# Moving the SiLU of the DeltaNet output gate z from the output-norm stage into the projection drain

A Trainium2 kernel in raw Bass, reviewed for correctness before it was run.

## The reference

~~~python
import math, functools
import jax, jax.numpy as jnp
from jax import lax
import numpy as np
D_MODEL = 1024
BATCH = 1
SEQ = 1024
DEPTH = 1
DEC_BATCH = 8
DEC_SEQ = 8
PAST_LEN = 8192
PAGE_SIZE = 128
H_A = 4
DK_A = 128
DV_A = 128
CONV_A = 4
CHUNK_A = 64
H_B = 4
DH_B = 128
H_IDX = 8
D_IDX = 64
TOPK_MAX = 256
Q_BLOCK = 128
N_BUCKETS = 32
MAX_DIST = 2048
D_FF = 2816
CONV_F = 3
EPS = 1e-6
QKV_A = H_A * (2 * DK_A + DV_A)
IN_SIZES = (QKV_A, H_A, H_A, H_A * DV_A, 3 * H_B * DH_B, H_IDX * D_IDX, D_IDX, H_IDX, D_MODEL, D_MODEL)
IN_TOTAL = sum(IN_SIZES)
kernel_name = 'hybrid_deltanet_dsa_convffn_step'
def rms_norm(x, g):
    xf = x.astype(jnp.float32)
    y = xf * lax.rsqrt(jnp.mean(xf * xf, axis=-1, keepdims=True) + EPS)
    return (y * g.astype(jnp.float32)).astype(x.dtype)
def l2_normalize(x):
    xf = x.astype(jnp.float32)
    return (xf * lax.rsqrt(jnp.sum(xf * xf, axis=-1, keepdims=True) + EPS)).astype(x.dtype)
def split_cols(h):
    parts, start = [], 0
    for size in IN_SIZES:
        parts.append(h[..., start:start + size])
        start += size
    return parts
def causal_dwconv(x, buf, w):
    width, t = w.shape[0], x.shape[1]
    xp = jnp.concatenate([buf.astype(x.dtype), x], axis=1)
    out = xp[:, 0:t] * w[0]
    for j in range(1, width):
        out = out + xp[:, j:j + t] * w[j]
    return out, xp[:, t:]
def gated_delta_rule(q, k, v, g, beta, s0):
    f32 = jnp.float32
    b, t, h, dk = q.shape
    dv = v.shape[-1]
    c = math.gcd(t, CHUNK_A)
    n = t // c
    def blocks(a):
        a = a.astype(f32).reshape((b, n, c, h) + a.shape[3:])
        return jnp.moveaxis(a, 3, 2).swapaxes(0, 1)
    qc, kc, vc, gc, bc = blocks(q), blocks(k), blocks(v), blocks(g), blocks(beta)
    gcum = jnp.cumsum(gc, axis=-1)
    tril = jnp.tril(jnp.ones((c, c), bool))
    strict = jnp.tril(jnp.ones((c, c), bool), -1)
    gamma = jnp.exp(jnp.where(tril, gcum[..., :, None] - gcum[..., None, :], -jnp.inf))
    kb = kc * bc[..., None]
    a_mat = jnp.where(strict, jnp.einsum('nbhid,nbhjd->nbhij', kb, kc) * gamma, 0.0)
    rhs = jnp.concatenate([kb * jnp.exp(gcum)[..., None], vc * bc[..., None]], axis=-1)
    sol = lax.linalg.triangular_solve(jnp.eye(c, dtype=f32) + a_mat, rhs,
                                      left_side=True, lower=True, unit_diagonal=True)
    w_mat, u_mat = sol[..., :dk], sol[..., dk:]
    attn = jnp.where(tril, jnp.einsum('nbhid,nbhjd->nbhij', qc, kc) * gamma, 0.0)
    g_last = gcum[..., -1]
    q_dec = qc * jnp.exp(gcum)[..., None]
    k_dec = kc * jnp.exp(g_last[..., None] - gcum)[..., None]
    def step(s, xs):
        w_c, u_c, q_c, attn_c, k_c, gl = xs
        v_new = u_c - jnp.einsum('bhcd,bhde->bhce', w_c, s)
        o = jnp.einsum('bhcd,bhde->bhce', q_c, s) + jnp.einsum('bhij,bhje->bhie', attn_c, v_new)
        s = s * jnp.exp(gl)[..., None, None] + jnp.einsum('bhcd,bhce->bhde', k_c, v_new)
        return s, o
    s_fin, o = lax.scan(step, s0.astype(f32), (w_mat, u_mat, q_dec, attn, k_dec, g_last))
    o = jnp.moveaxis(o.swapaxes(0, 1), 2, 3).reshape(b, t, h, dv)
    return o.astype(q.dtype), s_fin.astype(s0.dtype)
def rel_bucket(dist):
    nd = jnp.maximum(dist, 0)
    max_exact = N_BUCKETS // 2
    nf = jnp.maximum(nd, max_exact).astype(jnp.float32)
    large = max_exact + (jnp.log(nf / max_exact) / math.log(MAX_DIST / max_exact)
                         * (N_BUCKETS - max_exact)).astype(jnp.int32)
    large = jnp.minimum(large, N_BUCKETS - 1)
    return jnp.where(nd < max_exact, nd, large)
def dsa_attend(q, q_idx, w_idx, q_pos, k_idx_keys, gather_kv, rel_bias):
    f32 = jnp.float32
    n_keys = k_idx_keys.shape[1]
    top_k = min(TOPK_MAX, n_keys // 4)
    key_pos = jnp.arange(n_keys, dtype=jnp.int32)
    dots = jnp.einsum('bthd,bsd->bths', q_idx, k_idx_keys) * (D_IDX ** -0.5)
    score = jnp.einsum('bths,bth->bts', jax.nn.relu(dots), w_idx).astype(f32)
    admissible = key_pos[None, :] <= q_pos[:, None]
    score = jnp.where(admissible[None], score, -jnp.inf)
    _, idx = lax.top_k(score, top_k)
    k_sel, v_sel = gather_kv(idx)
    dist = q_pos[None, :, None] - idx
    bias = jnp.moveaxis(rel_bias[rel_bucket(dist)], 3, 2)
    logits = jnp.einsum('bthd,btkhd->bthk', q, k_sel).astype(f32) * (DH_B ** -0.5) + bias.astype(f32)
    logits = jnp.where((dist >= 0)[:, :, None, :], logits, -jnp.inf)
    p = jax.nn.softmax(logits, axis=-1)
    return jnp.einsum('bthk,btkhd->bthd', p.astype(v_sel.dtype), v_sel)
def prompt_attention(qb, kb, vb, q_idx, k_idx, w_idx, rel_bias):
    b, t = qb.shape[:2]
    nb = t // Q_BLOCK
    bidx = jnp.arange(b)[:, None, None]
    def gather(idx):
        return kb[bidx, idx], vb[bidx, idx]
    def to_blocks(a):
        return jnp.moveaxis(a.reshape((b, nb, Q_BLOCK) + a.shape[2:]), 1, 0)
    def one_block(xs):
        q_blk, qi_blk, wi_blk, i = xs
        q_pos = i * Q_BLOCK + jnp.arange(Q_BLOCK, dtype=jnp.int32)
        return dsa_attend(q_blk, qi_blk, wi_blk, q_pos, k_idx, gather, rel_bias)
    out = lax.map(one_block, (to_blocks(qb), to_blocks(q_idx), to_blocks(w_idx), jnp.arange(nb, dtype=jnp.int32)))
    return jnp.moveaxis(out, 0, 1).reshape(b, t, H_B, DH_B)
def sample_attention(qb, kb, vb, q_idx, k_idx, w_idx, cache_k, cache_v, cache_idx_k, page_table, layer, rel_bias):
    b, t = qb.shape[:2]
    past = page_table.shape[1] * PAGE_SIZE
    k_idx_past = cache_idx_k[layer, page_table].reshape(b, past, D_IDX)
    k_idx_keys = jnp.concatenate([k_idx_past.astype(k_idx.dtype), k_idx], axis=1)
    bidx = jnp.arange(b)[:, None, None]
    def gather(idx):
        in_past = (idx < past)[..., None, None]
        pidx = jnp.minimum(idx, past - 1)
        phys = page_table[bidx, pidx // PAGE_SIZE]
        off = pidx % PAGE_SIZE
        nidx = jnp.clip(idx - past, 0, t - 1)
        k_sel = jnp.where(in_past, cache_k[layer, phys, off].astype(kb.dtype), kb[bidx, nidx])
        v_sel = jnp.where(in_past, cache_v[layer, phys, off].astype(vb.dtype), vb[bidx, nidx])
        return k_sel, v_sel
    q_pos = past + jnp.arange(t, dtype=jnp.int32)
    return dsa_attend(qb, q_idx, w_idx, q_pos, k_idx_keys, gather, rel_bias)
def decoder_layer(x, conv_a_buf, rec_a, ffn_buf, attend, w_in, conv_a_w, a_log, dt_bias, norm_a_g,
                  w_proj_a, w_proj_b, w_out, norm1_g, norm2_g, w_up, conv_f_w, conv_f_b, w_down):
    f32 = jnp.float32
    b, t, _ = x.shape
    xn = rms_norm(x, norm1_g)
    (qkv_a, beta_raw, a_raw, z_a, qkv_b, q_idx, k_idx, w_idx, gate_a, gate_b) = split_cols(xn @ w_in)
    conv_qkv, conv_a_new = causal_dwconv(qkv_a, conv_a_buf, conv_a_w)
    conv_qkv = jax.nn.silu(conv_qkv)
    hk = H_A * DK_A
    qa = l2_normalize(conv_qkv[..., :hk].reshape(b, t, H_A, DK_A)) * (DK_A ** -0.5)
    ka = l2_normalize(conv_qkv[..., hk:2 * hk].reshape(b, t, H_A, DK_A))
    va = conv_qkv[..., 2 * hk:].reshape(b, t, H_A, DV_A)
    beta = jax.nn.sigmoid(beta_raw)
    g = -jnp.exp(a_log.astype(f32)) * jax.nn.softplus(a_raw.astype(f32) + dt_bias.astype(f32))
    o_a, rec_a_new = gated_delta_rule(qa, ka, va, g, beta, rec_a)
    o_a = rms_norm(o_a, norm_a_g) * jax.nn.silu(z_a.reshape(b, t, H_A, DV_A))
    hb = H_B * DH_B
    qb = qkv_b[..., :hb].reshape(b, t, H_B, DH_B)
    kb = qkv_b[..., hb:2 * hb].reshape(b, t, H_B, DH_B)
    vb = qkv_b[..., 2 * hb:].reshape(b, t, H_B, DH_B)
    o_b = attend(qb, kb, vb, q_idx.reshape(b, t, H_IDX, D_IDX), k_idx, w_idx * (H_IDX ** -0.5))
    merged = (jax.nn.sigmoid(gate_a) * (o_a.reshape(b, t, -1) @ w_proj_a)
              + jax.nn.sigmoid(gate_b) * (o_b.reshape(b, t, -1) @ w_proj_b))
    x = x + merged @ w_out
    up, ffn_new = causal_dwconv(rms_norm(x, norm2_g) @ w_up, ffn_buf, conv_f_w)
    gate_f, val_f = jnp.split(up + conv_f_b, 2, axis=-1)
    x = x + (jax.nn.silu(gate_f) * val_f) @ w_down
    return x, (kb, vb, k_idx, conv_a_new, rec_a_new, ffn_new)
def setup_inputs(seed: int = 0) -> dict:
    key = jax.random.key(seed)
    ks = jax.random.split(key, 32)
    f32 = jnp.float32
    n_pages = PAST_LEN // PAGE_SIZE
    n_used = DEC_BATCH * n_pages
    n_pool = n_used + n_used // 4
    def nrm(k, shape, scale):
        return jax.random.normal(k, shape, f32) * scale
    page_table = jax.random.permutation(ks[0], n_pool)[:n_used].reshape(DEC_BATCH, n_pages).astype(jnp.int32)
    dt = jnp.exp(jax.random.uniform(ks[13], (DEPTH, H_A), f32, math.log(1e-3), math.log(1e-1)))
    return {
        'x_prompt': nrm(ks[1], (BATCH, SEQ, D_MODEL), 1.0),
        'x_sample': nrm(ks[2], (DEC_BATCH, DEC_SEQ, D_MODEL), 1.0),
        'cache_k': nrm(ks[3], (DEPTH, n_pool, PAGE_SIZE, H_B, DH_B), 1.0),
        'cache_v': nrm(ks[4], (DEPTH, n_pool, PAGE_SIZE, H_B, DH_B), 1.0),
        'cache_idx_k': nrm(ks[5], (DEPTH, n_pool, PAGE_SIZE, D_IDX), 1.0),
        'state_a_conv': nrm(ks[6], (DEPTH, DEC_BATCH, CONV_A - 1, QKV_A), 1.0),
        'state_a_rec': nrm(ks[7], (DEPTH, DEC_BATCH, H_A, DK_A, DV_A), 0.1),
        'state_ffn_conv': nrm(ks[8], (DEPTH, DEC_BATCH, CONV_F - 1, 2 * D_FF), 1.0),
        'page_table': page_table,
        'w_in': nrm(ks[9], (DEPTH, D_MODEL, IN_TOTAL), D_MODEL ** -0.5),
        'conv_a_w': nrm(ks[10], (DEPTH, CONV_A, QKV_A), CONV_A ** -0.5),
        'a_log': jnp.log(jax.random.uniform(ks[11], (DEPTH, H_A), f32, 1.0, 16.0)),
        'dt_bias': dt + jnp.log(-jnp.expm1(-dt)),
        'norm_a_g': 1.0 + nrm(ks[12], (DEPTH, DV_A), 0.02),
        'w_proj_a': nrm(ks[14], (DEPTH, H_A * DV_A, D_MODEL), (H_A * DV_A) ** -0.5),
        'w_proj_b': nrm(ks[15], (DEPTH, H_B * DH_B, D_MODEL), (H_B * DH_B) ** -0.5),
        'w_out': nrm(ks[16], (DEPTH, D_MODEL, D_MODEL), D_MODEL ** -0.5),
        'rel_bias': nrm(ks[17], (N_BUCKETS, H_B), 0.5),
        'norm1_g': 1.0 + nrm(ks[18], (DEPTH, D_MODEL), 0.02),
        'norm2_g': 1.0 + nrm(ks[19], (DEPTH, D_MODEL), 0.02),
        'w_up': nrm(ks[20], (DEPTH, D_MODEL, 2 * D_FF), D_MODEL ** -0.5),
        'conv_f_w': nrm(ks[21], (DEPTH, CONV_F, 2 * D_FF), CONV_F ** -0.5),
        'conv_f_b': nrm(ks[22], (DEPTH, 2 * D_FF), 0.02),
        'w_down': nrm(ks[23], (DEPTH, D_FF, D_MODEL), D_FF ** -0.5),
        'final_g': 1.0 + nrm(ks[24], (D_MODEL,), 0.02),
    }
def reference(x_prompt, x_sample, cache_k, cache_v, cache_idx_k, state_a_conv, state_a_rec, state_ffn_conv,
              page_table, w_in, conv_a_w, a_log, dt_bias, norm_a_g, w_proj_a, w_proj_b, w_out, rel_bias,
              norm1_g, norm2_g, w_up, conv_f_w, conv_f_b, w_down, final_g):
    bp = x_prompt.shape[0]
    dtp = x_prompt.dtype
    attend_prompt = functools.partial(prompt_attention, rel_bias=rel_bias)
    xp, xs = x_prompt, x_sample
    new_p, new_s = [], []
    for l in range(DEPTH):
        lw = (w_in[l], conv_a_w[l], a_log[l], dt_bias[l], norm_a_g[l], w_proj_a[l], w_proj_b[l], w_out[l],
              norm1_g[l], norm2_g[l], w_up[l], conv_f_w[l], conv_f_b[l], w_down[l])
        attend_sample = functools.partial(sample_attention, cache_k=cache_k, cache_v=cache_v,
                                          cache_idx_k=cache_idx_k, page_table=page_table, layer=l,
                                          rel_bias=rel_bias)
        xp, st_p = decoder_layer(xp, jnp.zeros((bp, CONV_A - 1, QKV_A), dtp),
                                 jnp.zeros((bp, H_A, DK_A, DV_A), dtp),
                                 jnp.zeros((bp, CONV_F - 1, 2 * D_FF), dtp), attend_prompt, *lw)
        new_p.append(st_p)
        xs, st_s = decoder_layer(xs, state_a_conv[l], state_a_rec[l], state_ffn_conv[l], attend_sample, *lw)
        new_s.append(st_s)
    y_prompt = rms_norm(xp, final_g)
    y_sample = rms_norm(xs, final_g)
    k_p, v_p, kidx_p, conv_a_p, rec_a_p, ffn_conv_p = [jnp.stack(a) for a in zip(*new_p)]
    k_s, v_s, kidx_s, conv_a_s, rec_a_s, ffn_conv_s = [jnp.stack(a) for a in zip(*new_s)]
    return (y_prompt, y_sample, k_p, v_p, kidx_p, conv_a_p, rec_a_p, ffn_conv_p,
            k_s, v_s, kidx_s, conv_a_s, rec_a_s, ffn_conv_s)
_drawn_inputs = setup_inputs
def setup_inputs(seed=0):
    import zlib
    import numpy as np
    out = dict(_drawn_inputs(seed))
    spreads = {}
    factors = {'norm_a_g': 8.0, 'norm2_g': 2.807, 'conv_f_b': 4.082, 'final_g': 8.119, 'rel_bias': 3.41}
    for name, (base, spread) in spreads.items():
        noise = np.random.default_rng([zlib.crc32(name.encode()), seed]).standard_normal(out[name].shape)
        drawn = base * np.exp(spread * noise) if base else spread * noise
        out[name] = __import__('jax').numpy.asarray(drawn.astype(out[name].dtype))
    for name, factor in factors.items():
        out[name] = (out[name] * factor).astype(out[name].dtype)
    return out
~~~

## The kernel before

This version passed the check below.

Parts that the change does not touch are left out, as marked.

~~~python
from contextlib import ExitStack
import numpy as np
import concourse.bass as bass
from concourse import mybir
F32 = mybir.dt.float32
F32R = mybir.dt.float32r
BF16 = mybir.dt.bfloat16
I32 = mybir.dt.int32
U32 = mybir.dt.uint32
ALU = mybir.AluOpType
ACT = mybir.ActivationFunctionType
AX = mybir.AxisListType
P = 128
DM, SEQ, DEC_B, DEC_T = 1024, 1024, 8, 8
NS = DEC_B * DEC_T
T = SEQ + NS
KD = DM // P
H, DH = 4, 128
HI, DI = 8, 64
PAST, PAGE = 8192, 128
N_PAGES = PAST // PAGE
TOPK = 256
NT = SEQ // P
FF = 2816
FC = FF // P
EPS = 1e-6
N_BUCKETS, MAX_DIST = 32, 2048
CK_ROWS = 640 * PAGE
CI_ROWS = 640 * 8
ARENA = 53000
NEG, MARK = -1e30, -3e38
OUT = -2.0 ** 100
TINY = 2.0 ** -126
BITS = 31
FAR = 1e6
TOKENS = [(0, 512), (512, 512), (1024, NS)]
THIRD = 364
THIRDS = [(0, THIRD, 0), (THIRD, THIRD, 512), (2 * THIRD, T - 2 * THIRD, 1024)]
A_CH = 3 * H
PR_Z, PR_Q, PR_K, PR_GA, PR_GB, PR_N = 12, 16, 20, 24, 32, 40
REV = SEQ + P
VEC = {}
# ... lines 43 to 49 left out
N_VEC = _vec_columns()
CONSTS = ["IDN", "ONES", "UP", "UPS", "ST", "STS", "BLK", "CAU", "NEW", "L0", "L1", "L2", "L3", "L4", "L5", "L6",
          "THR", "BEQ", "IOT"]
C_AT = {n: i * P for i, n in enumerate(CONSTS)}
N_CONST = len(CONSTS) * P
BASE = N_CONST + N_VEC + 160 + 3 * 80 + 2304 + 2 * P + DEC_T + 512 + KD * T
# ... lines 56 to 103 left out
def program(nc, a, o, s):
    with ExitStack() as ctx:
        def sb(name, n, dt=F32, parts=P):
            return ctx.enter_context(nc.sbuf_tensor(name, [parts, n], dt))
        def lasting(name):
            return ctx.enter_context(nc.semaphore(name))
        phase = []
        def sem(name):
            phase.append(nc.alloc_semaphore(name))
            return phase[-1]
        def end_phase():
# ... lines 115 to 117 left out
            phase.clear()
        def sems(name, n):
            return [sem(f"{name}{k}") for k in range(n)]
        base = sb("base", BASE)
        early = ctx.enter_context(ExitStack())
        rest = early.enter_context(nc.sbuf_tensor("rest", [P, ARENA - BASE], F32))
        psum = ctx.enter_context(nc.psum_tensor("psum", [P, 4096], F32))
# ... lines 125 to 128 left out
        PP = [psum[:, 0:1536], psum[:, 1536:3072]]
        BK = [psum[:, k * 512:(k + 1) * 512] for k in range(8)]
# ... lines 131 to 156 left out
        XN = at(take(KD * T), KD * T).rearrange("p (k t) -> p k t", t=T)
        qi = take(4 * T)
        QI = at(qi, 4 * T).rearrange("p (c t) -> p c t", t=T)
        KI = at(take(T), T)
        CW = SEQ + 3
        CI = [at(qi + b * CW, CW) for b in range(3)]
        SQ = [at(qi + 3 * CW + b * SEQ, SEQ) for b in range(2)]
# ... lines 164 to 166 left out
        WB = [at(w, 4096).rearrange("p (k n) -> p k n", n=512) for w in (wb, wb2)]
        WIX = at(wb2, KD * 640).rearrange("p (k n) -> p k n", n=640)
        WSM = at(take(KD * 16), KD * 16).rearrange("p (k n) -> p k n", n=16)
        stg = take(4 * T)
        STG = [at(stg + b * T, T) for b in range(4)]
        vst = take(2 * 512)
        VST = [at(vst + b * 512, 512) for b in range(2)]
        z = take(KD * T)
        X = at(z, KD * T).rearrange("p (k t) -> p k t", t=T)
        SCW = PAST // 2 + NS
        SC = at(z, SCW)
        QB = at(z + SCW, 1024).rearrange("p (b n) -> p b n", n=P)
        CM = at(z + SCW + 1024, 1024).rearrange("p (b n) -> p b n", n=P)
        CV = [at(z + b * SEQ, SEQ) for b in range(4)]
        SQ += [at(wb2 + 4096, SEQ), at(vst, SEQ)]
        KT = [at(z + SCW + 2048 + b * 1024, 1024).rearrange("p (o n) -> p o n", n=P) for b in range(2)]
        assert SCW + 4096 <= KD * T
        TILES = range(2, NT)
        W_AT = [P * (i * (i + 1) // 2 - 3) for i in range(NT)]
        scores_at = z + SCW
        SCP = [at(scores_at + W_AT[i], P * (i + 1)) if i in TILES else None for i in range(NT)]
        search = scores_at + P * 33
        CNT, TARGET, BELOW, FLIP, CAND, SIGN, SIGNS, AGAIN, MAGN, CARRY = [at(search + 8 * k, NT) for k in range(10)]
        FLIP_I, CAND_I, MAGN_I, CARRY_I, BELOW_I = [v.bitcast(I32) for v in (FLIP, CAND, MAGN, CARRY, BELOW)]
        assert search + 80 <= z + KD * T
        pg = take(4096)
        RP = [at(pg + 512 + b * 1024, 1024) for b in range(2)]
        PG = [at(pg + b * 1024, 1024).rearrange("p (o n) -> p o n", n=P) for b in range(4)]
        names = ["LV", "LI", "BV", "BI", "LA", "LB", "KEY", "KPG", "KOF", "KNEW", "ACC", "LT1", "LT2", "LT3"]
        LST = {n: at(pg + k * TOPK, TOPK) for k, n in enumerate(names)}
# ... lines 197 to 199 left out
        RL = [at(kg2 + b * 512, 512) for b in range(2)]
        PTI = at(kg2 + 1024, 4, I32)
        PIX = at(kg2 + 1032, 32, I32)
        PIF = at(kg2 + 1064, 4)
        WLT = at(kg2 + 1072, P)
        WCOL = at(kg2 + 1200, 8)
        NK = at(kg2 + 1216, 512)
        PTR = at(kg2 + 1728, N_PAGES)
        PTRI = at(kg2 + 1792, N_PAGES, I32)
        KINT = at(kg2 + 1856, TOPK, I32)
        TIE = RP
        SEEN = [None if i not in TILES else at(pg + 2560 + W_AT[i] // 2, P * (i + 1) // 2, BF16) if i < 6 else
                at(kg2 + 2112 + (W_AT[i] - W_AT[6]) // 2, P * (i + 1) // 2, BF16) for i in range(NT)]
        RANK = [at(kg2, 1024), at(kg2 + 2112, 1024)]
        M8 = at(take(8), 8)
        MI8 = at(take(8), 8, U32)
        DMY = at(take(8), 8)
        KG = [at(z + 4096, 4096).rearrange("p (n d) -> p n d", d=512), at(kg2, 4096).rearrange("p (n d) -> p n d", d=512)]
        QBC = [at(pg + b * 2048, 2048) for b in range(2)]
        QKS = at(take(512), 512).rearrange("p (c t) -> p c t", t=NS)
        ISC = [at(take(8), 8, I32) for b in range(2)]
        PDM = at(take(4), 4)
        coas = take(A_CH * 27)
        COAS = at(coas, A_CH * 27).rearrange("p (c t) -> p c t", t=27)
        SEL = at(take(16), 16)
# ... lines 225 to 246 left out
        N_SEEK = BITS + 1
# ... lines 248 to 250 left out
        N_A = 6
        s_gp, s_gat = sem("gates_psum"), sem("gates_out")
        GATES_FIRST = 6
        NORMED = 2 * H
        ROOT_AFTER = 7
        SILU_AFTER = {6: (2,), 7: (3,), 9: (4,), 10: (5,), 11: (6,), 12: (7,), 14: (8,), 15: (9, 10, 11)}
        LOAD_AFTER = {5: (0, 1, 2, 3, 4), 6: (5,), 7: (6,), 9: (7,), 10: (8,), 11: (9, 10), 13: (11,)}
        STORE_AFTER = {8: (0,), 9: (1,), 10: (2, 3), 12: (4,), 13: (5,), 14: (6, 8), 15: (7, 9, 10, 11)}
        assert sorted(sum(SILU_AFTER.values(), ())) == list(range(2, A_CH))
        assert sorted(sum(LOAD_AFTER.values(), ())) == sorted(sum(STORE_AFTER.values(), ())) == list(range(A_CH))
        N_OUT = 4 * N_A + NT + 1 + 2
# ... lines 262 to 273 left out
        def gather_rows(pool, own, ring, cache, s_in, s_u, isc, pdm, beside=None):
# ... lines 275 to 293 left out
            own.n = n0 + 48
        def thirds_out(act, out, b, func):
            act.activation(out[:, 0:2 * THIRD].rearrange("p (g n) -> p g n", n=THIRD),
                           PP[b][:, 0:1024].rearrange("p (g n) -> p g n", n=512)[:, :, 0:THIRD], func)
# ... lines 298 to 301 left out
        with nc.Block() as block:
            @block.sync
            def _(sp):
# ... lines 305 to 312 left out
                sp.dma_start(CM, a["COMB"]).then_inc(s_cmd, 16)
                sp.wait_ge(s_free[1], 3)
                sp.dma_start(o["KIDX"], KI[0:DI, :]).then_inc(s_kidx, 16)
                sp.wait_ge(s_sm, 1)
                sp.dma_start(WB[1], a["WG"][1]).then_inc(s_load[1], 16)
                with sp.Fori(0, N_A // 2) as i:
                    for b in range(2):
                        for c in range(4):
                            sp.wait_ge(s_free[c % 2], i * 4 + (U0[c % 2] + 2 * b + c // 2 + 1))
                            sp.dma_start(s["PR"][bass.ds(i * 8 + (4 * b + c), 1), :, :].rearrange("o p n -> p (o n)"),
                                         STG[c]).then_inc(s_sto[c], 16)
                        sp.wait_ge(s_full[1], i * 4 + (U0[1] + 2 * b + 2))
                        sp.dma_start(WB[b], a["WG"][bass.ds(i * 2 + (b + 2), 1), :, :].rearrange("o p n -> p (o n)")
                                     .rearrange("p (k n) -> p k n", n=512)).then_inc(s_load[b], 16)
                for c in range(4):
                    sp.wait_ge(s_sto[c], 16 * N_A)
                sp.dma_start(QKS, s["PR"][PR_Q:PR_Q + 8, :, SEQ:T].rearrange("c p t -> p c t")).then_inc(s_qks, 16)
                for t in range(NT + 1):
                    sp.wait_ge(s_vst[t % 2], t // 2 + 1)
# ... lines 332 to 341 left out
                for g in range(16):
                    c = g % 4
                    sp.wait_ge(s_gat, g + 1)
                    sp.dma_start(s["PR"][PR_GA + g], STG[c]).then_inc(s_sto[c], 16)
                    if g in (3, 7):
                        b = (g // 4 + 1) % 2
# ... lines 348 to 390 left out
            def _(pe):
                pe.wait_ge(s_const, 32)
                uses = [0, 0]
                def project(b, K, weights, rhs, used=None):
                    n = uses[b] if used is None else used
                    if used is not None or n:
                        pe.wait_ge(s_free[b], n)
                    for k in range(K):
                        for t0, n, c0 in THIRDS:
# ... lines 400 to 425 left out
                pe.wait_ge(s_xn, KD)
                pe.wait_ge(s_free[0], uses[0])
                for t0, n, c0 in THIRDS:
                    for k in range(KD):
# ... lines 430 to 432 left out
                uses[0] += 1
                pe.wait_ge(s_free[0], uses[0])
                pe.wait_ge(s_sel, 1)
                pe.wait_ge(s_std, 1)
# ... lines 437 to 447 left out
                def scores(j, final):
                    for g in range(4):
# ... lines 450 to 460 left out
                        for bb in range(2):
# ... lines 462 to 466 left out
                            last.then_inc(s_cmb[bb], 1)
                pe.wait_ge(s_free[1], uses[1])
                transpose_keys(0, 0)
                pe.wait_ge(s_wl, 1)
# ... lines 471 to 483 left out
                for i in TILES:
                    L = P * (i + 1)
# ... lines 486 to 535 left out
                for b in range(2):
                    pe.wait_ge(s_free[b], uses[b])
                for g in range(GATES_FIRST):
                    gate_chunk(g)
# ... lines 540 to 558 left out
            def _(act):
# ... lines 560 to 562 left out
                for k in range(KD):
                    act.wait_ge(s_x[k // 2], 16)
                    if k >= 2:
                        act.wait_ge(s_sqa1, max(1, k - 2))
                    act.activation(STG[k % 2], X[:, k, :], ACT.Square).then_inc(s_sq, 1)
                act.wait_ge(s_sqmm, 1)
                act.wait_ge(s_const, 32)
                act.activation(STG[0][:, 0:SEQ], psum[:, 3072:4096], ACT.Ln, scale=1.0 / DM, bias=eps).then_inc(s_ln1, 1)
                act.wait_ge(s_sqmm, 2)
                act.activation(STG[0][:, SEQ:T], BK[6][:, 0:NS], ACT.Ln, scale=1.0 / DM, bias=eps).then_inc(s_ln1, 1)
                act.wait_ge(s_ln1, 2)
                act.activation(RN1, STG[0], ACT.Exp, scale=-0.5).then_inc(s_std, 1)
                act.wait_ge(s_full[0], 3)
                thirds_out(act, PARTS, 0, ACT.Copy).then_inc(s_free[0], 1)
                act.wait_ge(s_sm, 1)
                act.activation(smw[:, 0:NT, :], BK[6][:, 0:NT * 16].rearrange("p (t c) -> p t c", c=16), ACT.Copy)
                act.activation(smw[0:NS, NT, :], BK[6][0:NS, NT * 16:(NT + 1) * 16], ACT.Copy)
                act.activation(smw[:, NT + 1, :], BK[6][:, (NT + 1) * 16:(NT + 2) * 16], ACT.Copy).then_inc(s_smc, 1)
                with act.Fori(0, 8) as j:
                    for g in range(4):
# ... lines 583 to 587 left out
                for i in TILES:
                    L = P * (i + 1)
# ... lines 590 to 592 left out
                        act.wait_ge(s_lg, u + 1)
                        act.activation(RP[u % 2][:, 0:L], psum[:, 1024 * (u % 4):1024 * (u % 4) + L], ACT.Relu,
                                       scale=wabs[:, i, h:h + 1]).then_inc(s_rpe[u % 2], 1)
                        u += 1
                def chunk_out(n):
                    b = n % 2
                    if n >= 4:
                        act.wait_ge(s_sto[n % 4], 16 * (n // 4))
                    act.wait_ge(s_full[b], U0[b] + n // 2 + 1)
                    thirds_out(act, STG[n % 4], b, ACT.Copy).then_inc(s_free[b], 1)
                def values_out(t):
                    n = P if t < NT else NS
                    if t >= 2:
                        act.wait_ge(s_vo[t % 2], 16 * (t // 2))
                    act.wait_ge(s_vps, t + 1)
                    act.activation(VST[t % 2][0:n, :], BK[6 + t % 2][0:n, :], ACT.Copy).then_inc(s_vst[t % 2], 1)
                def sample_qk_out(b):
                    act.wait_ge(s_vo[b], 16 * (5 - b))
                    act.wait_ge(s_qkp, b + 1)
                    act.activation(VST[b][0:NS, :], BK[6 + b][0:NS, :], ACT.Copy).then_inc(s_qke, 1)
                def projection_out(n):
                    if n < 4 * N_A:
# ... lines 615 to 619 left out
                def gate_out(g):
                    act.wait_ge(s_sto[g % 4], 16 * (N_A + g // 4))
                    act.wait_ge(s_gp, g + 1)
                    thirds_out(act, STG[g % 4], g % 2, ACT.Sigmoid).then_inc(s_gat, 1)
                def count(step):
                    act.wait_ge(s_seek, step + 1)
# ... lines 626 to 640 left out
                def silu(n):
                    act.wait_ge(s_cv, n + 2)
                    act.activation(CV[n % 4], CV[n % 4], ACT.Silu).then_inc(s_cva, 1)
                    if n < NORMED:
                        if n >= 4:
# ... lines 646 to 667 left out
            def _(dve):
# ... lines 669 to 678 left out
                for k in range(KD):
                    dve.wait_ge(s_wix[k // 2], 16)
                    dve.tensor_scalar(WIX[:, k, :], WIX[:, k, :], V("g1", k), None, ALU.mult).then_inc(s_wixg, 1)
                    if k:
                        dve.wait_ge(s_sq, k + 1)
                        if k > 1:
                            dve.wait_ge(s_sqa1, k - 1)
                        dve.tensor_tensor(SUMSQ, STG[0] if k == 1 else SUMSQ, STG[k % 2], ALU.add).then_inc(s_sqa1, 1)
                dve.tensor_reduce(SEL, ident.rearrange("p (g r) -> p r g", g=4)[:, 0:16, :], AX.X, ALU.add).then_inc(s_sel, 1)
                dve.wait_ge(s_std, 1)
                def index_out(c):
# ... lines 690 to 693 left out
                    dve.tensor_tensor(out[:, two].rearrange("p (g n) -> p g n", n=THIRD),
                                      PP[b][:, 0:1024].rearrange("p (g n) -> p g n", n=512)[:, :, 0:THIRD],
                                      RN1[:, two].rearrange("p (g n) -> p g n", n=THIRD), ALU.mult)
                    dve.tensor_tensor(out[:, 2 * THIRD:T], PP[b][:, 1024:1024 + T - 2 * THIRD], RN1[:, 2 * THIRD:T], ALU.mult).then_inc(s_free[b], 1)
                for c in range(2):
                    index_out(c)
# ... lines 700 to 708 left out
                own(dve.memset(SC[0:NS, PAST // 2:SCW], NEG))
                dve.wait_ge(s_free[0], 2)
                dve.wait_ge(s_free[1], 3)
                own.settle()
                for h in range(HI):
# ... lines 714 to 769 left out
                for i in TILES:
                    W = SCP[i]
# ... lines 772 to 846 left out
                for i in TILES:
                    L = P * (i + 1)
# ... lines 849 to 864 left out
                for n, i in enumerate(TILES):
                    L = P * (i + 1)
# ... lines 867 to 883 left out
                L = LST
# ... lines 885 to 996 left out
        HD = H * DH
        ASCALE = DH ** -0.5
        NSC = DEC_B * (DEC_T + 3)
        OA = at(work, H * T).rearrange("p (h t) -> p h t", t=T)
        OB = at(work + H * T, H * T).rearrange("p (h t) -> p h t", t=T)
        top[0] = work + 2 * H * T
        work2 = top[0]
        QKV = at(take(A_CH * T), A_CH * T).rearrange("p (c t) -> p c t", t=T)
        S0 = at(take(DEC_B * HD), DEC_B * HD).rearrange("p (b h e) -> p b h e", b=DEC_B, h=H)
        GATES = at(take(2 * (NT + 1) * H), 2 * (NT + 1) * H).rearrange("p (k t h) -> p k t h", k=2, h=H)
        G, BETA = GATES[:, 0, :, :], GATES[:, 1, :, :]
        BKT, MNG, SBI = [at(work + H * T + c, n) for c, n in ((0, P), (P, P), (2 * P, HD))]
        GT1 = at(take((NT + 1) * H), (NT + 1) * H).rearrange("p (t h) -> p t h", h=H)
        EXPA = at(take(H), H)
        z2 = top[0]
        SQS = [at(take(NORMED * NS), NORMED * NS) for _ in range(2)]
        SIN = at(take(A_CH * NS), A_CH * NS).rearrange("p (c t) -> p c t", t=NS)
        SAS = at(take(A_CH * 3 * DEC_B), A_CH * 3 * DEC_B).rearrange("p (c t) -> p c t", t=3 * DEC_B)
        CIS = at(take(A_CH * NSC), A_CH * NSC).rearrange("p (c b t) -> p c b t", c=A_CH, b=DEC_B)
        CVS = at(take(A_CH * NS), A_CH * NS).rearrange("p (c b t) -> p c b t", c=A_CH, b=DEC_B)
        CVT = at(take(A_CH * NS), A_CH * NS).rearrange("p (c b t) -> p c b t", c=A_CH, b=DEC_B)
        assert top[0] <= coas, top[0]
        top[0] = z2
        BUFS = ["KC", "VC", "R", "D", "GM", "ATT", "BM", "BL0", "BL1", "TI", "UI", "YS", "KBG", "KDC", "VB", "NW", "QD", "VN"]
        TILE = [{n: take(HD) for n in BUFS} for _ in range(2)]
        TILE.append(TILE[0])
        SMALL = [{n: at(take(8), 8) for n in ("GB", "GC", "EX", "GD", "BG")} for _ in range(2)]
        SMALL.append(SMALL[0])
        ST = [at(take(HD), HD) for _ in range(2)]
        OSQ, OZ, ORT, ORN = [[at(TILE[0]["KC"] + (2 * n + b) * T, T) for b in range(2)] for n in range(4)]
        assert 8 * T <= len(BUFS) * HD
        EQ = at(TILE[1]["KC"], N_BUCKETS * P).rearrange("p (m n) -> p m n", m=N_BUCKETS)
        EQR = at(TILE[1]["KC"] + N_BUCKETS * P, N_BUCKETS * P).rearrange("p (m n) -> p m n", m=N_BUCKETS)
        assert 2 * N_BUCKETS * P <= len(BUFS) * HD
        GBJ = at(take(DEC_B * H), DEC_B * H)
        ELS = at(take(DEC_B * H), DEC_B * H)
        KDM = [at(take(HD), HD) for _ in range(2)]
        assert top[0] <= ARENA, top[0]
        s_qkv, s_in = sems("tile_pair_in", 4), sem("tile_pairs_in")
        s_si, s_cvs, s_cvsa, s_coa = sem("sample_conv_in"), sem("sample_conv"), sem("sample_silu"), sem("conv_state_stored")
        s_bkt, s_eq, s_eqr, s_eqd = sem("buckets"), sem("buckets_one_hot"), sem("buckets_biased"), sem("bias_summed")
        s_ort = sems("out_norm_root", 2)
        s_qkn, s_nrt, s_sqa, s_nmp, s_nme = sem("sample_normed"), sem("sample_root"), sem("sample_squares"), sem("sample_sums"), sem("sample_norm")
        s_gexp, s_gabs, s_gate, s_s0 = sem("decay_rate"), sem("gate_abs"), sem("gates"), sem("sample_state_in")
        LEV = [6, 6, 2]
# ... lines 1042 to 1053 left out
        STAGES = [stages(lev) for lev in LEV]
        DONE = [{e: sem(f"tile{x}_{e}") for e in ("pe", "dve", "act", "pool")} for x in range(3)]
# ... lines 1056 to 1060 left out
        def shapes(x):
            n = P if x < 2 else NS
            B = {k: at(v, HD) for k, v in TILE[x].items()}
# ... lines 1064 to 1070 left out
            return n, mat, tok, feat, bank, pm, pt, pf
        def over_heads(m, n):
            return m.unsqueeze(1).to_broadcast([n, H, n])
        def over_dims(col, n):
            return col.unsqueeze(2).to_broadcast([n, H, DH])
        state = ST[0].rearrange("p (h e) -> p h e", h=H)
        decayed = ST[1].rearrange("p (h e) -> p h e", h=H)
        s_kdm, s_kdu, s_sps, s_sns = sems("keys_by_batch", 2), sems("keys_by_batch_used", 2), sem("states_psum"), sem("states_new")
        s_gbj, s_els, s_elp, s_s0d = sem("decay_by_batch"), sem("decay_exp"), sem("decay_psum"), sem("states_decayed")
        s_rec, s_z, s_zs = sem("states_stored"), sems("z_in", 2), sems("z_silu", 2)
        s_osq, s_onp, s_one = sems("out_squares", 2), sems("out_norm_psum", 2), sems("out_norm", 2)
        s_on = sems("out_normed", 2)
        with nc.Block() as block:
            @block.sync
            def _(sp):
                sp.dma_start(SIN, s["PR"][0:A_CH, :, SEQ:T].rearrange("c p t -> p c t")).then_inc(s_si, 16)
                sp.dma_start(SAS, a["SA"]).then_inc(s_si, 16)
                for i in range(4):
                    sp.dma_start(QKV[:, :, 2 * P * i:2 * P * (i + 1)],
# ... lines 1090 to 1097 left out
                await_stage(sp, 1, "dve", "s", 3)
                sp.dma_start(o["REC"], state).then_inc(s_rec, 16)
                sp.wait_ge(s_sns, DEC_B)
                sp.dma_start(o["RECS"], S0).then_inc(s_rec, 16)
                for h in range(H):
                    if h >= 2:
                        sp.wait_ge(s_on[h % 2], h // 2)
                    sp.dma_start(OZ[h % 2], s["PR"][PR_Z + h]).then_inc(s_z[h % 2], 16)
                sp.wait_ge(s_rec, 32)
            @block.gpsimd
            def _(pool):
# ... lines 1109 to 1325 left out
            def _(act):
# ... lines 1327 to 1334 left out
                act.wait_ge(s_cvs, 1)
                act.activation(QKV[:, :, SEQ:T], CVS.rearrange("p c b t -> p c (b t)"), ACT.Silu).then_inc(s_cvsa, 1)
                act.wait_ge(s_cvsa, 1)
                act.activation(SQS[0].rearrange("p (c t) -> p c t", t=NS), QKV[:, 0:NORMED, SEQ:T], ACT.Square).then_inc(s_sqa, 1)
# ... lines 1339 to 1342 left out
                def loads(x, i, cols, cols_v):
                    _, _, _, feat, _, _, _, _ = shapes(x)
                    alone(act)
                    done(x, "act", act.activation(feat["KC"], cols, ACT.Copy))
                    done(x, "act", act.activation(feat["VC"], cols_v, ACT.Copy))
                def exponents(x, i):
                    n, mat, tok, feat, bank, pm, pt, pf = shapes(x)
# ... lines 1350 to 1358 left out
                def copy_out(x, i, stage, dst, src, scale=1.0):
                    await_stage(act, x, "pe", stage, i)
                    if stage == "o":
                        alone(act)
                    done(x, "act", act.activation(dst, src, ACT.Copy, scale=scale))
                act.wait_ge(s_qkn, 1)
                with act.Fori(0, NT // 2) as i:
# ... lines 1366 to 1406 left out
                copy_out(x, 0, "vn", tok["VN"], pt[1])
                copy_out(x, 0, "o", OA[:, :, SEQ:T], pf[2])
                await_stage(act, x, "act", "o")
                act.wait_ge(s_sns, DEC_B)
                for h in range(H):
                    b = h % 2
                    if h >= 2:
                        act.wait_ge(s_onp[b], h // 2)
                    act.activation(OSQ[b], OA[:, h, :], ACT.Square).then_inc(s_osq[b], 1)
                    act.wait_ge(s_z[b], 16 * (h // 2 + 1))
                    act.activation(OZ[b], OZ[b], ACT.Silu).then_inc(s_zs[b], 1)
                    if h >= 2:
                        act.wait_ge(s_on[b], h // 2)
                    act.wait_ge(s_onp[b], h // 2 + 1)
                    act.activation(ORT[b], PP[b][:, 0:T], ACT.Ln, scale=1.0 / DH, bias=eps).then_inc(s_ort[b], 1)
                    act.wait_ge(s_ort[b], h // 2 + 1)
                    act.activation(ORN[b], ORT[b], ACT.Exp, scale=-0.5).then_inc(s_one[b], 1)
            @block.vector
            def _(dve):
                own = Own(dve, own_v, counts["dve"])
# ... lines 1427 to 1581 left out
                        dve.tensor_scalar(KDM[b % 2][0:NS, :], at(TILE[x]["KDC"], HD)[0:NS, :], C("BEQ", NS)[:, b:b + 1], None,
                                          ALU.mult).then_inc(s_kdm[b % 2], 1)
                    if b >= 2:
                        k = b - 2
                        dve.wait_ge(s_sps, k + 1)
                        dve.wait_ge(s_s0d, k + 1)
                        dve.tensor_tensor(S0[:, k, :, :], S0[:, k, :, :], BK[4 + k % 2].rearrange("p (h e) -> p h e", h=H), ALU.add).then_inc(s_sns, 1)
                for h in range(H):
                    b = h % 2
                    dve.wait_ge(s_zs[b], h // 2 + 1)
                    own(dve.scalar_tensor_tensor(out=OA[:, h, :], in0=OA[:, h, :], scalar=V("gn"), in1=OZ[b], op0=ALU.mult, op1=ALU.mult))
                    dve.wait_ge(s_one[b], h // 2 + 1)
                    own.settle()
                    dve.tensor_tensor(OA[:, h, :], OA[:, h, :], ORN[b], ALU.mult).then_inc(s_on[b], 1)
                    if h in (0, 1):
                        sum_bias(h + 2)
                dve.wait_ge(s_eqd, H)
                for f in range(2):
                    lgv = lgs.rearrange("p (q f h) -> p f q h", f=2, h=H)[:, f]
# ... lines 1601 to 1609 left out
        QF = at(take(H * T), H * T).rearrange("p (h t) -> p h t", h=H)
        KF = at(take(H * T), H * T).rearrange("p (h t) -> p h t", h=H)
        bias_at, v_at = take(H * SEQ), take(NT * HD)
        BIAS = at(bias_at, H * SEQ).rearrange("p (h j) -> p h j", h=H)
        VT = at(v_at, NT * HD).rearrange("p (t n) -> p t n", n=HD)
        VSN = at(take(HD), HD)
        VG = [at(take(4096), 4096).rearrange("p (n d) -> p n d", d=HD) for _ in range(2)]
        ISC2 = [at(take(8), 8, I32) for _ in range(2)]
        PDM2 = at(take(4), 4)
        LG = [at(take(REV), REV) for _ in range(3)]
        PTB = [at(take(SEQ), SEQ).rearrange("p (k n) -> p k n", n=P) for _ in range(2)]
        NM, RS = at(take(6), 6), at(take(6), 6)
        SPT = at(take(HD), HD)
        PNT = at(take(H * NS), H * NS)
        SRW = TOPK + DEC_T
        SR = at(take(H * SRW), H * SRW)[0:NS, :].rearrange("p (h k) -> p h k", h=H)
        TOES, HOT = LG[0:2], LG[2]
        RELB = at(take(H), H)
        lo = slice(0, NS)
        NX = at(take(H * NS), H * NS)[lo, :].rearrange("p (h b t) -> p h b t", h=H, b=DEC_B)
        BN = at(take(H * 64), H * 64)[lo, :].rearrange("p (h t m) -> p h t m", h=H, t=DEC_T)
        BNR = at(take(H * DEC_T), H * DEC_T)[lo, :].rearrange("p (h t) -> p h t", h=H)
        DQ = at(take(DEC_T), DEC_T)[lo, :]
        SM4 = at(take(8), 8)[lo, :]
        SVR = [at(take(2 * P), 2 * P) for _ in range(2)]
        HEAD_ROW = ident.rearrange("p (h r) -> p h r", r=NS // 2)[:, :, 0]
        assert top[0] <= ARENA, top[0]
        s_rel, s_qkf, s_toep, s_toc, s_toe = sem("bias_rows_in"), sem("q_k_in"), sem("bias_psum"), sem("bias_row"), sems("bias_row_stored", 2)
        s_bt, s_kps, s_nd = sem("bias_and_values_in"), sem("k_stored"), sem("new_dots")
        s_srp, s_sx, s_se, s_sp = sem("sample_rows"), sem("sample_shifted"), sem("sample_exp"), sem("sample_probs")
        s_ptp, s_pt2, s_nv, s_nvc = sem("sample_probs_psum"), sem("sample_probs_by_key"), sem("new_values"), sem("new_values_out")
        s_vgi, s_vgu = sems("values_in", 2), sems("values_used", 2)
        s_lgp, s_lgr, s_mx, s_ex, s_pn = sem("logits_psum"), sem("logits_read"), sem("maximum"), sem("exp_done"), sem("probs")
        s_tp, s_tc, s_ov, s_oc = sem("probs_transposed"), sem("probs_by_key"), sem("out_psum"), sem("out_copied")
        s_svz, s_svp, s_sve, s_svd = sem("sample_rows_cleared"), sem("sample_row_values"), sem("sample_rows_out"), sem("sample_values_by_dim")
        STEPS = [(i, h) for i in range(NT) for h in range(H)]
        NU = len(STEPS)
        with nc.Block() as block:
            @block.sync
            def _(sp):
                sp.dma_start(HOT[0:N_BUCKETS, :], a["HOT"]).then_inc(s_rel, 16)
                sp.dma_start(RELB[0:N_BUCKETS, :], a["RELB"]).then_inc(s_rel, 16)
                sp.dma_start(QF, s["PR"][PR_Q:PR_Q + H].rearrange("c p t -> p c t")).then_inc(s_qkf, 16)
                sp.dma_start(KF, s["PR"][PR_K:PR_K + H].rearrange("c p t -> p c t")).then_inc(s_qkf, 16)
                sp.dma_start(VT, o["VP"].rearrange("(t p) n -> p t n", p=P)).then_inc(s_bt, 16)
# ... lines 1655 to 1670 left out
            def _(pe):
# ... lines 1672 to 1703 left out
                def logits(u):
# ... lines 1705 to 1707 left out
                    L = P * (i + 1)
# ... lines 1709 to 1760 left out
            def _(act):
                for h in range(H):
                    act.wait_ge(s_toep, h + 1)
                    if h >= 2:
                        act.wait_ge(s_toe[h % 2], 16)
                    act.activation(TOES[h % 2], PP[h % 2][:, 0:REV], ACT.Copy).then_inc(s_toc, 1)
                act.wait_ge(s_sx, 1)
                act.activation(SR, SR, ACT.Exp).then_inc(s_se, 1)
                act.wait_ge(s_ptp, 1)
                act.activation(SPT, BK[0], ACT.Copy)
                act.activation(PNT[0:NS, :], BK[1][0:NS, 0:H * NS], ACT.Copy).then_inc(s_pt2, 1)
                act.wait_ge(s_nv, 1)
                act.activation(OB[:, :, SEQ:T], BK[7][:, 0:H * NS].rearrange("p (h q) -> p h q", h=H), ACT.Copy).then_inc(s_nvc, 1)
                for u in range(NU + 2):
                    if u < NU:
                        L = P * (STEPS[u][0] + 1)
# ... lines 1777 to 1780 left out
                    if 1 <= u <= NU:
# ... lines 1782 to 1786 left out
                        else:
                            act.wait_ge(s_svp, v // 2 + 1)
                        act.activation(SVR[v % 2], BK[7][:, 0:2 * P], ACT.Copy).then_inc(s_sve, 1)
                        L = P * (STEPS[v][0] + 1)
                        if v >= 2:
                            act.wait_ge(s_ov, v - 1)
                        act.wait_ge(s_tp, v + 1)
                        act.activation(PTB[v % 2].rearrange("p k n -> p (k n)")[:, 0:L], psum[:, 2048:2048 + L], ACT.Copy).then_inc(s_tc, 1)
                    if u >= 2:
                        v = u - 2
                        i, h = STEPS[v]
                        act.wait_ge(s_ov, v + 1)
                        act.activation(OB[:, h, i * P:(i + 1) * P], BK[6][:, 0:P], ACT.Copy).then_inc(s_oc, 1)
            @block.vector
            def _(dve):
# ... lines 1802 to 1875 left out
        TG = T // 4
        QUARTERS = [(g * TG, g * 512) for g in range(4)]
        PB = [psum[:, 2048 * b:2048 * (b + 1)] for b in range(2)]
        PBV = [p.rearrange("p (g n) -> p g n", n=512)[:, :, 0:TG] for p in PB]
        def quarters(x):
            return x.rearrange("p (g n) -> p g n", n=TG)
        class Space:
            def __init__(self, owner, name, n, dt=F32):
                self.all = owner.enter_context(nc.sbuf_tensor(name, [P, n], dt))
# ... lines 1885 to 1896 left out
        PADW = 2 + SEQ + DEC_B * (DEC_T + 2)
        OUTW = PADW - 2
# ... lines 1899 to 1902 left out
        PASSES = ((0, 0), (0, 1), (1, 0))
        with ExitStack() as stage:
            mem = Space(stage, "merge_and_up", 2 * 4096 + 4 * T)
            parts = Space(stage, "merge_and_up_parts", 2 * KD * T + 8192, F32R)
            OAB = at(work, KD * T).rearrange("p (k t) -> p k t", t=T)
            MG = OAB
            raw_at = mem.all
            RAW = [mem.take(4096).rearrange("p (k n) -> p k n", n=512) for _ in range(2)]
            SG = [[mem.take(T) for b in range(2)] for m in range(2)]
            SQ2 = SG[1]
            INP = [parts.take(KD * T).rearrange("p (k t) -> p k t", t=T) for _ in range(2)]
            up_at = parts.at
            WUP = [[parts.take(2048).rearrange("p (k n) -> p k n", n=2 * P) for _ in range(2)] for _ in range(2)]
            WUP = [[WUP[b][half] for b in range(2)] for half in range(2)]
            WPP = [[parts.all[:, up_at + 4096 + 1024 * (2 * p + b):up_at + 4096 + 1024 * (2 * p + b + 1)].rearrange("p (k n) -> p k n", n=P)
                    for b in range(2)] for p in range(2)]
            XP = INP
# ... lines 1920 to 1923 left out
            WU = [after_raw(1024).rearrange("p (k n) -> p k n", n=2 * P) for _ in range(2)]
            SFS = after_raw(2 * FC * 2 * DEC_B).rearrange("p (c t) -> p c t", t=2 * DEC_B)
            COFS = after_raw(2 * FC * 18).rearrange("p (c t) -> p c t", t=18)
            STEP = after_raw(8)
            assert used[0] <= 4096
            used[0] = 4096
            PADS = [[after_raw(PADW) for b in range(2)] for m in range(2)]
            CVG = [after_raw(OUTW) for b in range(2)]
            CVV = after_raw(OUTW)
            assert used[0] <= mem.n
            HS = [RT2, SUM]
# ... lines 1935 to 1952 left out
            with nc.Block() as block:
# ... lines 1954 to 2057 left out
                def _(act):
                    def high_merge(w):
                        if w >= 2:
                            chunk_done(act, w - 2)
                        if w % 4 == 0:
                            act.wait_ge(s_raw[w // 4], 32 if w < KD else 16)
                        act.activation(WPP[0][w % 2], raw_chunk(w), ACT.Copy).then_inc(s_mwh, 1)
                    def high_input(k):
                        act.activation(INP[0][:, k, :], OAB[:, k, :], ACT.Copy).then_inc(s_ih, 1)
                    def high_weights(b, chunk):
                        for half in range(2):
                            act.wait_ge(s_wu[half], chunk * 16 + 16)
                            act.activation(WUP[0][b][:, 4 * half:4 * half + 4, :], WU[half], ACT.Copy).then_inc(s_wh[half], 1)
                    def square(c):
                        act.wait_ge(s_me[c % 2], KD + c // 2 + 1)
# ... lines 2073 to 2075 left out
                    def high_tokens(k):
                        if k < KD - 1:
                            act.wait_ge(s_iu, k + 1)
                        else:
                            act.wait_ge(s_mf[1], KD + KD // 2)
                        act.activation(XP[0][:, k, :], X1[:, k, :], ACT.Copy, scale=V("g2", k)).then_inc(s_xh, 1)
                    for k in range(H):
                        high_input(k)
# ... lines 2084 to 2111 left out
                    def gate_silu(i, b, more):
# ... lines 2113 to 2117 left out
                        alone(act)
                        act.activation(CVG[b], CVG[b], ACT.Silu, bias=vec[:, bass.ds(i * 2 + (VEC["bf"] + b), 1)]).then_inc(s_sl[b], 1)
                    with act.Fori(0, FC // 2 - 1) as i:
                        for b in range(2):
# ... lines 2122 to 2237 left out
        ROUNDS, HALF = KD // 2, FC // 2
        with ExitStack() as stage:
            mem = Space(stage, "down", FC * T + 2 * HALF * 2 * P + 2 * T)
            parts = Space(stage, "down_parts", 4 * T + 8 * P, F32R)
            HH = mem.take(FC * T).rearrange("p (c t) -> p c t", t=T)
            WD = [mem.take(HALF * 2 * P).rearrange("p (k n) -> p k n", n=2 * P) for _ in range(2)]
            SQ2 = [mem.take(T) for _ in range(2)]
            HP = [[parts.take(T) for _ in range(2)] for _ in range(2)]
            WDP = [[parts.take(2 * P) for _ in range(2)] for _ in range(2)]
            FIRST = [0, 2, 6, 12, 17, FC]
# ... lines 2248 to 2251 left out
            with nc.Block() as block:
# ... lines 2253 to 2300 left out
                def _(act):
                    def high(r, k):
                        b = k % 2
                        act.wait_ge(s_used[b], r * HALF + k // 2)
                        act.activation(WDP[0][b], WD[k // HALF][:, k % HALF, :], ACT.Copy).then_inc(s_wh[b], 1)
                        act.activation(HP[0][b], HH[:, k, :], ACT.Copy).then_inc(s_hh[b], 1)
                    def square(m, r):
                        act.wait_ge(s_s[m], r)
# ... lines 2309 to 2411 left out
OUTS = {
# ... lines 2413 to 2415 left out
SCRATCH = {"PR": (PR_N, P, T), "H": (FC, P, T), "QS": (NS, 512), "TOE": (H, P, REV)}
def build(nc, arrays):
    a = {n: nc.dram_tensor(f"in_{n}", v.shape, mybir.dt.from_np(v.dtype), kind="ExternalInput").ap() for n, v in arrays.items()}
    o = {n: nc.dram_tensor(f"out_{n}", shape, F32, kind="ExternalOutput").ap() for n, shape in OUTS.items()}
    s = {n: nc.dram_tensor(f"tmp_{n}", shape, F32, kind="Internal").ap() for n, shape in SCRATCH.items()}
# ... lines 2421 to 2444 left out
~~~

## The change

The output gate z needs a SiLU before it multiplies the normalised DeltaNet output. The change applies it while ScalarE drains the four z chunks of the input projection from PSUM, so scratch `PR` already holds silu(z). The output-norm loop then loses one full-width ACTIVATE per head on its critical engine. VectorE waits directly on the z load, and the semaphore pair for the separate SiLU goes away.

~~~diff
--- before.py
+++ after.py
@@ -598,9 +598,9 @@
                     b = n % 2
                     if n >= 4:
                         act.wait_ge(s_sto[n % 4], 16 * (n // 4))
                     act.wait_ge(s_full[b], U0[b] + n // 2 + 1)
-                    thirds_out(act, STG[n % 4], b, ACT.Copy).then_inc(s_free[b], 1)
+                    thirds_out(act, STG[n % 4], b, ACT.Silu if PR_Z <= n < PR_Q else ACT.Copy).then_inc(s_free[b], 1)
                 def values_out(t):
                     n = P if t < NT else NS
                     if t >= 2:
                         act.wait_ge(s_vo[t % 2], 16 * (t // 2))
@@ -1076,9 +1076,9 @@
         state = ST[0].rearrange("p (h e) -> p h e", h=H)
         decayed = ST[1].rearrange("p (h e) -> p h e", h=H)
         s_kdm, s_kdu, s_sps, s_sns = sems("keys_by_batch", 2), sems("keys_by_batch_used", 2), sem("states_psum"), sem("states_new")
         s_gbj, s_els, s_elp, s_s0d = sem("decay_by_batch"), sem("decay_exp"), sem("decay_psum"), sem("states_decayed")
-        s_rec, s_z, s_zs = sem("states_stored"), sems("z_in", 2), sems("z_silu", 2)
+        s_rec, s_z = sem("states_stored"), sems("z_in", 2)
         s_osq, s_onp, s_one = sems("out_squares", 2), sems("out_norm_psum", 2), sems("out_norm", 2)
         s_on = sems("out_normed", 2)
         with nc.Block() as block:
             @block.sync
@@ -1412,10 +1412,8 @@
                     b = h % 2
                     if h >= 2:
                         act.wait_ge(s_onp[b], h // 2)
                     act.activation(OSQ[b], OA[:, h, :], ACT.Square).then_inc(s_osq[b], 1)
-                    act.wait_ge(s_z[b], 16 * (h // 2 + 1))
-                    act.activation(OZ[b], OZ[b], ACT.Silu).then_inc(s_zs[b], 1)
                     if h >= 2:
                         act.wait_ge(s_on[b], h // 2)
                     act.wait_ge(s_onp[b], h // 2 + 1)
                     act.activation(ORT[b], PP[b][:, 0:T], ACT.Ln, scale=1.0 / DH, bias=eps).then_inc(s_ort[b], 1)
@@ -1587,9 +1585,9 @@
                         dve.wait_ge(s_s0d, k + 1)
                         dve.tensor_tensor(S0[:, k, :, :], S0[:, k, :, :], BK[4 + k % 2].rearrange("p (h e) -> p h e", h=H), ALU.add).then_inc(s_sns, 1)
                 for h in range(H):
                     b = h % 2
-                    dve.wait_ge(s_zs[b], h // 2 + 1)
+                    dve.wait_ge(s_z[b], 16 * (h // 2 + 1))
                     own(dve.scalar_tensor_tensor(out=OA[:, h, :], in0=OA[:, h, :], scalar=V("gn"), in1=OZ[b], op0=ALU.mult, op1=ALU.mult))
                     dve.wait_ge(s_one[b], h // 2 + 1)
                     own.settle()
                     dve.tensor_tensor(OA[:, h, :], OA[:, h, :], ORN[b], ALU.mult).then_inc(s_on[b], 1)
~~~

## The check

The check is the build for the chip, then a run in the instruction-level simulator with its race detector on. The run must end, and the outputs must be finite and agree with the reference within bounds. The ways it can end:

A. it passes
B. a data race: two accesses to the same memory (SBUF, PSUM or DRAM) that nothing orders, a PSUM bank conflict among them
C. a semaphore race: a wait that different increments can meet, or an increment or clear that is not ordered with a wait and can change what the wait sees
D. deadlock or hang: instructions wait on each other for ever, whether the build finds the cycle, the simulator stops, or the run times out
E. NaN or inf turns up in an output or on the way
F. wrong values: finite, but they differ from the reference by more than the check allows
G. a read of memory that was never written or still holds another tile's data, or an access out of bounds
H. the build refuses the kernel: no space, an operand or instruction that the hardware rules do not allow, or a check of the builder such as low-precision accumulation
I. the chip stops the program with an error

## The review, before the run

**Projection side.** `chunk_out(n)` runs for n below `4 * N_A` = 24, and chunk n goes through `STG[n % 4]` to row n of `PR`. The range `PR_Z <= n < PR_Q` is 12 to 15, exactly the four z rows that `s["PR"][PR_Z + h]` loads later. Rows 0–11 (conv input) and 16–23 (q and k) stay `ACT.Copy`. `thirds_out` takes `func` as a parameter and already serves `ACT.Sigmoid` in `gate_out`. The waits on `s_sto` and `s_full` and the increment of `s_free` are unchanged. Safe.

**Numerics.** These chunks were copied unscaled before, so PSUM already holds the final z and SiLU commutes with the store and load. The same table function ran on the same fp32 values. Safe.

**z semaphore.** `s_z[b]` gets 16 for heads b and b+2. VectorE waits for `16 * (h // 2 + 1)`, which is 16 and then 32. The second load into `OZ[b]` is issued after `sp.wait_ge(s_on[h % 2], h // 2)`. That increment follows VectorE's read of the first load, so `OZ` reuse is ordered and the counts are unambiguous.

**Deadlock.** ScalarE loses one wait and VectorE swaps one for an earlier event. No cycle appears: sync needs `s_sns` and `s_on`, ScalarE needs `s_onp` and `s_on`, and VectorE needs `s_z` and `s_one`.

**OA, the place of least trust.** ScalarE reads the head with `act.activation(OSQ[b], OA[:, h, :], ACT.Square)`. VectorE overwrites it in place with `scalar_tensor_tensor(out=OA[:, h, :], in0=OA[:, h, :], ...)`. The square must finish reading before that write.

Before the change VectorE first waited on `s_zs[b]`, which the ScalarE SiLU raised. That SiLU came after the Square in ScalarE's in-order stream, so the wait also proved the Square complete.

Now VectorE waits only on `s_z[b]`, raised by a sync-queue DMA. For heads 0 and 1 sync's gate is the states being done (`s_sns` at 8). For heads 2 and 3 it also waits on `s_on`, which VectorE itself raises. Nothing in that chain passes through `Square(h)`. The wait that does, `dve.wait_ge(s_one[b], h // 2 + 1)`, comes after the in-place write.

Take h = 0. ScalarE passes `act.wait_ge(s_sns, DEC_B)` and starts the Square. After the same event sync loads `OZ[0]` and VectorE writes `OA[:, 0, :]`. The two are siblings with no edge between them. An earlier wait in VectorE's stream cannot help, because the Square itself starts only after VectorE's last `s_sns` increment.

For h = 1, VectorE's earlier `s_one[0]` wait covers only through `Exp(0)`, and `Square(1)` comes after that on ScalarE. Heads 2 and 3 repeat the pattern.

The same lost edge also ordered ScalarE's `copy_out(x, 0, "o", OA[:, :, SEQ:T], pf[2])` before VectorE's read of the sample columns. ScalarE waits for it with `await_stage(act, x, "act", "o")`, but the shown VectorE code has no such wait.

Timing may hide this. The z load is 128 × 1088 fp32, about 557 KB and several microseconds including the roughly 2 µs fixed cost in the Trainium skill's "DMA: Bandwidth & Descriptors". The Square takes about 1.1 µs, so values could come out right. A detector that asks for ordering still reports a ScalarE read against a VectorE write. On an unlucky schedule the sum of squares would include already gated values.

**Other buffers.** `OSQ`, `ORT`, `ORN` and the PSUM halves keep their `s_osq`, `s_onp`, `s_one` and `s_on` edges. No shape, allocation or operand kind is new.

A 3%, B 92%, C 1%, D 1%, E 0.5%, F 1.5%, G 0.5%, H 0.5%, I 0%.

Forecast: B

## The result

The version failed with a data race.

~~~text
RaceCondition: Single-core race (core 0)
READ(base) without proper synchronization with prior op WRITE(base) which is Activation instruction #646, but this READ is only synchronized with Activation instructions through #645.
Prior Instruction I-4995 : ACT Activation wait:S[consts_in]>=32 out=[dt.float32@base_set+7321:[[15001, 128], [1088, 4], [1, 64]]] in=[dt.float32@psum_set+1024:[[4096, 128], [1, 256]], 0, 1, 0] func=ActivationFunctionType.Copy  update:S[tile2_act]++1
Current Instruction I-5374 : DVE TensorScalarPtr wait:S[z_in0]>=16 out=[dt.float32@base_set+6297:[[15001, 128], [1, 1088]]] in=[dt.float32@base_set+6297:[[15001, 128], [1, 1088]], dt.float32@base_set+2456:[[15001, 128], [1, 1]], dt.float32@rest_set+19440:[[37999, 128], [1, 1088]]] op0=AluOpType.mult reverse0=False op1=AluOpType.mult reverse1=False apply_transpose=False is_tensor_scalar_addr=False is_scalar_tensor_tensor=True is_tensor_tensor_scan=False negate_second_output=False  update:S[own_dve]++1
~~~

## The repair

A later version passed the same check. Against the failing version:

~~~diff
--- before.py
+++ after.py
@@ -1580,18 +1580,21 @@
                         dve.tensor_scalar(KDM[b % 2][0:NS, :], at(TILE[x]["KDC"], HD)[0:NS, :], C("BEQ", NS)[:, b:b + 1], None,
                                           ALU.mult).then_inc(s_kdm[b % 2], 1)
                     if b >= 2:
                         k = b - 2
                         dve.wait_ge(s_sps, k + 1)
                         dve.wait_ge(s_s0d, k + 1)
                         dve.tensor_tensor(S0[:, k, :, :], S0[:, k, :, :], BK[4 + k % 2].rearrange("p (h e) -> p h e", h=H), ALU.add).then_inc(s_sns, 1)
                 for h in range(H):
                     b = h % 2
+                    if h == 0:
+                        await_stage(dve, x, "act", "o")
+                    dve.wait_ge(s_osq[b], h // 2 + 1)
                     dve.wait_ge(s_z[b], 16 * (h // 2 + 1))
                     own(dve.scalar_tensor_tensor(out=OA[:, h, :], in0=OA[:, h, :], scalar=V("gn"), in1=OZ[b], op0=ALU.mult, op1=ALU.mult))
                     dve.wait_ge(s_one[b], h // 2 + 1)
                     own.settle()
                     dve.tensor_tensor(OA[:, h, :], OA[:, h, :], ORN[b], ALU.mult).then_inc(s_on[b], 1)
                     if h in (0, 1):
                         sum_bias(h + 2)
                 dve.wait_ge(s_eqd, H)
                 for f in range(2):
~~~

## Why

The fault is the replacement of `dve.wait_ge(s_zs[b], h // 2 + 1)` by `dve.wait_ge(s_z[b], 16 * (h // 2 + 1))`, together with the removal of the ScalarE line that raised `s_zs`. The old wait did two jobs. It said that silu(z) was ready, and it carried ScalarE's progress to VectorE. The new wait tracks only the z load.

The offsets in the message identify the accesses. The earlier one writes `base_set+7321` as 4 rows of 64 columns, stride 1088, and updates `tile2_act`. Since 7321 − 1024 = 6297, this is `copy_out(x, 0, "o", OA[:, :, SEQ:T], pf[2])`, the sample tokens of all four heads. The later one reads `base_set+6297`, 1088 columns, and waits for `z_in0` >= 16. That is `scalar_tensor_tensor` for h = 0 on `OA[:, 0, :]`. Columns 1024 to 1087 overlap, so a read may come before its data is written.

In code order ScalarE emits the copy, then `await_stage(act, x, "act", "o")`, then waits for `s_sns`, then emits `Square(0)`. Before the change `Silu` on `OZ[0]` followed and raised `s_zs[0]`, so VectorE's wait implied both copy and Square.

After the change VectorE's edges reach ScalarE only through #645, while the copy is #646. The activation printed just before the copy is the "vn" one, which fits #645, but the message does not name it. The z load cannot close the gap: the sync queue's shown waits ahead of the z loads are on a VectorE stage, `s_sns` and `s_on`, none raised by this copy.

The same lost edge exposes a second pair: `act.activation(OSQ[b], OA[:, h, :], ACT.Square)` reads a head that VectorE overwrites in place. The run stopped at the first pair, so this second race was not reported. It follows from the code, because VectorE's next wait on ScalarE, `s_one[b]`, comes after the overwrite.

The repair adds three lines. `if h == 0: await_stage(dve, x, "act", "o")` orders the copy before VectorE's first read of `OA` in this loop, and program order carries that to later heads. `dve.wait_ge(s_osq[b], h // 2 + 1)` orders each Square before the overwrite. `s_osq[b]` rises once for each head of that parity, so the targets 1, 1, 2, 2 for h = 0 to 3 are exact. Both are real ordering edges, so this is a cure. It adds no cycle in the shown code: `Square(h)` needs VectorE's results for heads up to h − 2 at most.

The `s_osq` wait may be enough alone. ScalarE awaits the copy before any Square, so `s_osq` implies the copy by the same kind of chain that `s_zs` used. `await_stage` alone would leave the Square unordered. Neither half was run alone.

The SiLU in `chunk_out` and the choice of rows 12 to 15 have nothing to do with the fault. The repair leaves them as they are, and the later version passes. The evidence does not settle whether the failing version would have given wrong values, because the detector stopped it.

## On a chip

The hazard is real on a chip: the Trainium skill's "Trainium Architecture — The Big Picture" says that engines run independently and that unsynchronised access to the same memory is a real hazard. VectorE could read sample columns before the copy lands, or overwrite a head while Square still reads it, which could give wrong values. How often is not shown; the z load of several microseconds may hide it for head 0, so this rests on that page and the code, not on a chip run.

## The review in hindsight

The forecast was right. The deciding step was to ask what else the deleted `s_zs` wait had proved: "so the wait also proved the Square complete". The review then followed the new `s_z` chain back and found that it does not pass through `Square(h)`.

The ranking differed from the tool's. The review treated the Square against the in-place write as the main case and gave the copy into `OA[:, :, SEQ:T]` one short paragraph. The copy is what was reported, as an early read on h = 0. It comes before every Square on ScalarE, and on h = 0 the very same VectorE instruction conflicts with both.

The sentence "A detector that asks for ordering still reports a ScalarE read against a VectorE write" therefore named the wrong pair for the first report. The timing argument likewise compared only the Square with the z load and did not weigh the copy. Both pairs have the same cause, and the repair orders both.

## What to carry to other kernels

When a step on one engine is removed or moved and its semaphore goes with it, list everything earlier in that engine's stream that the old wait also covered, then find a remaining wait for each item. Here the deleted wait stood for two unrelated accesses to `OA`, a copy into it and a square reading it. A DMA completion wait proves the load and whatever the issuing queue waited for, not any further progress of another engine. Look hardest at in-place updates, where an earlier reader or writer or a later reader on another engine needs an edge, though one wait may cover several of them.
